# A change to a kernel

A Trainium2 kernel in raw Bass. Each change is traced through the code before it is run; then its result is given, and at the end why.

## The inputs

From the reference program:

~~~python
D_MODEL = 1024
BATCH = 1
SEQ = 256
DEPTH = 1
D_MIX = D_MODEL
D_POOL = D_MIX // 2
POOL_WINDOWS = (2, 4, 8, 16)
N_POOL_GROUPS = len(POOL_WINDOWS)
POOL_GROUP = D_POOL // N_POOL_GROUPS
D_ATTN = D_MIX - D_POOL
HEAD_DIM = 64
N_HEADS = D_ATTN // HEAD_DIM
DILATED_PATTERNS = ((128, 1), (512, 4), (2048, 16))
Q_BLOCK = 128
N_EXPERTS = 32
TOP_K = 4
D_EXPERT = D_MODEL
SWIGLU_LIMIT = 7.0
SWIGLU_ALPHA = 1.702
EPS = 1e-5
NEG_INF = -1e30
kernel_name = 'hybrid_pool_dilated_attn_moe'
_drawn_inputs = setup_inputs
def setup_inputs(seed: int = 0) -> dict:
    key = jax.random.key(seed)
    ks = jax.random.split(key, 14)
    f32 = jnp.float32
    d_in = D_POOL + 3 * D_ATTN
    nrm = lambda k, shape, scale: jax.random.normal(k, shape, f32) * scale
    return {
        'x': nrm(ks[0], (BATCH, SEQ, D_MODEL), 1.0),
        'g_mix': 1.0 + nrm(ks[1], (DEPTH, D_MODEL), 0.02),
        'w_in': nrm(ks[2], (DEPTH, D_MODEL, d_in), D_MODEL ** -0.5),
        'w_pool': nrm(ks[3], (DEPTH, N_POOL_GROUPS, POOL_GROUP, POOL_GROUP), POOL_GROUP ** -0.5),
        'pool_scale': 1.0 + nrm(ks[4], (DEPTH, D_POOL), 0.02),
        'w_out': nrm(ks[5], (DEPTH, D_MIX, D_MODEL), D_MIX ** -0.5),
        'g_ffn': 1.0 + nrm(ks[6], (DEPTH, D_MODEL), 0.02),
        'w_router': nrm(ks[7], (DEPTH, D_MODEL, N_EXPERTS), D_MODEL ** -0.5),
        'b_router': nrm(ks[8], (DEPTH, N_EXPERTS), 0.01),
        'w_gu': nrm(ks[9], (DEPTH, N_EXPERTS, D_MODEL, 2 * D_EXPERT), D_MODEL ** -0.5),
        'b_gu': nrm(ks[10], (DEPTH, N_EXPERTS, 2 * D_EXPERT), 0.01),
        'w_down': nrm(ks[11], (DEPTH, N_EXPERTS, D_EXPERT, D_MODEL), D_EXPERT ** -0.5),
        'b_down': nrm(ks[12], (DEPTH, N_EXPERTS, D_MODEL), 0.01),
        'g_final': 1.0 + nrm(ks[13], (D_MODEL,), 0.02),
    }
def setup_inputs(seed=0):
    import zlib
    import numpy as np
    out = dict(_drawn_inputs(seed))
    spreads = {}
    factors = {'b_gu': 8.0, 'b_down': 8.0, 'g_final': 2.745}
    for name, (base, spread) in spreads.items():
        noise = np.random.default_rng([zlib.crc32(name.encode()), seed]).standard_normal(out[name].shape)
        drawn = base * np.exp(spread * noise) if base else spread * noise
        out[name] = __import__('jax').numpy.asarray(drawn.astype(out[name].dtype))
    for name, factor in factors.items():
        out[name] = (out[name] * factor).astype(out[name].dtype)
    return out
~~~

## The kernel

This version passes the check below. Parts that the changes do not touch are left out, as marked.

~~~python
from contextlib import ExitStack
import concourse.bass as bass
import numpy as np
from concourse import mybir
F32 = mybir.dt.float32
F32R = mybir.dt.float32r
I32 = mybir.dt.int32
U32 = mybir.dt.uint32
ALU = mybir.AluOpType
ACT = mybir.ActivationFunctionType
AX = mybir.AxisListType
P = 128
T, D = 256, 1024
TT = T // P
DC = D // P
DP = 512
DA = 512
H, HD = 8, 64
WINDOWS = (2, 4, 8, 16)
PATTERNS = ((128, 1), (512, 4), (2048, 16))
E, K, FE = 32, 4, 1024
LIMIT, ALPHA, EPS = 7.0, 1.702, 1e-5
NEG = -1e30
SLOTS = 64
PAD = 16
# ... lines 26 to 39 stand in the diff
def constants():
    c = np.zeros((P, N_CONST), np.float32)
    def put(name, a):
        lo, hi = _AT[name]
        c[:a.shape[0], lo:hi] = a
    r = np.arange(P)
# ... lines 46 to 59 stand in the diff
                 w_gu, b_gu, w_down, b_down, g_final, consts, out):
    KB = 1024
    with ExitStack() as ctx:
        def sem(name):
            return ctx.enter_context(nc.semaphore(name))
# ... lines 65 to 67 left out
        def at(name, shape, dt, off):
            size = 4
            for s in shape[1:]:
                size *= s
            assert off + size <= arena_bytes, (name, off, size)
# ... lines 73 to 127 stand in the diff
            for s in shape[1:]:
                size *= s
            top[0] += (size + 31) // 32 * 32
            return at(name, shape, dt, top[0] - (size + 31) // 32 * 32)
# ... lines 132 to 146 stand in the diff
        i8 = small("i8", [P, TT, 8], U32)
        i4 = small("i4", [P, TT, K])
        nv1 = small("nv1", [P, TT])
# ... lines 150 to 164 left out
        ps = ctx.enter_context(nc.psum_tensor("ps", [P, 8, 512], F32))
# ... lines 166 to 168 left out
        def c_(name, rows=P):
            lo, hi = _AT[name]
            return cst[0:rows, lo:hi]
        def bc(ap, *dims):
            return ap.broadcast_to(list(dims))
# ... lines 174 to 180 stand in the diff
        out_weighted, out_ready = sem("out_weighted"), [sem(f"out_ready{t}") for t in range(TT)]
        stored = sem("stored")
        squares, inv_ready, rstd_ready, scaled = sem("squares"), sem("inv_ready"), sem("rstd_ready"), sem("scaled")
# ... lines 184 to 202 stand in the diff
            sem("top_ready"), sem("exp4_done"), sem("mask_ready"), sem("ranked"), sem("comb_ready"),
            sem("comb_turned"))
        rounds_ready, ysc_zeroed, dispT_zeroed, comb2_zeroed = (
            sem("rounds_ready"), sem("ysc_zeroed"), sem("dispT_zeroed"), sem("comb2_zeroed"))
        unit_used = sem("unit_used")
        bias_turned, biasT_ready, bias_added = sem("bias_turned"), sem("biasT_ready"), sem("bias_added")
        gu_copied, outputs_ready = sem("gu_copied"), sem("outputs_ready")
        gu_turned, gate_clipped, up_clipped = sem("gu_turned"), sem("gate_clipped"), sem("up_clipped")
        sig_done, gsig_done, act_ready = sem("sig_done"), sem("gsig_done"), sem("act_ready")
        disp_ready, gated_ready, gathered, xT_ready = (
            sem("disp_ready"), sem("gated_ready"), sem("gathered"), sem("xT_ready"))
        pair_copied, disp_turned, dispT_ready = sem("pair_copied"), sem("disp_turned"), sem("dispT_ready")
        scattered, added, pair_taken = sem("scattered"), sem("added"), sem("pair_taken")
# ... lines 216 to 220 left out
        def buffer(half, k):
            return (half * ITER_U + PRE_U + k) % RAW
# ... lines 223 to 239 stand in the diff
                else:
                    u = first - GU_U
# ... lines 242 to 265 stand in the diff
            def iteration(j, half, last):
                i = j * 2 + half
                a = pair_of(i) * 2
                nxt = pair_of(i + 1) * 2
                for k in range(EARLY, ITER_U + (0 if last else EARLY)):
# ... lines 271 to 273 left out
                    sp.wait_ge(unit_used, i * ITER_U + PRE_U + at_ - RAW + 1)
# ... lines 275 to 293 left out
        def _(pool):
            steps = [0]
            def link(ins):
                steps[0] += 1
                ins.then_inc(pool_step, 1)
                pool.wait_ge(pool_step, steps[0])
# ... lines 300 to 314 left out
            pool.tensor_tensor(mixT[:, 4:8, :], mixT[:, 4:8, :], uT[:, :, PAD:W], ALU.subtract).then_inc(pooled_ready, 1)
            pool.wait_ge(attended, 2)
            pool.memset(ysc[:, 0, :], 0.0).then_inc(ysc_zeroed, 1)
            pool.wait_ge(projected, 3)
            pool.memset(comb2[:], 0.0).then_inc(comb2_zeroed, 1)
            pool.memset(dispT[:, 1, :, :], 0.0).then_inc(dispT_zeroed, 1)
            pool.wait_ge(scaled, 2 * TT)
            pool.memset(ysc[:, 1, :], 0.0).then_inc(ysc_zeroed, 1)
            pool.wait_ge(rounds_ready, 1)
            last_pair = pool.snap(pool.value_load(further[0:1, 0:1], min_val=0, max_val=T // SLOTS - 1) * PAIRS + (PAIRS - 1))
            pool.wait_ge(gfin_loaded, 16)
            pool.wait_ge(added, last_pair * 4 + 6 + TT)
            pool.tensor_tensor(outs[:, 0, :], acc[:, 0, :], gfin[:], ALU.mult).then_inc(out_weighted, 1)
        @block.scalar
        def _(act):
# ... lines 330 to 386 stand in the diff
            def turned_scaled(t):
                act.wait_ge(h2_turned, 2 * t + 1)
                for c in range(4):
                    ins = act.activation(h2T[:, c, t * P:(t + 1) * P], ps[:, 4 + 2 * t, c * P:(c + 1) * P], ACT.Copy,
                                         scale=vecT[:, DC + 4 + c:DC + 5 + c])
                ins.then_inc(h2T_act, 1)
            def root(t):
                act.wait_ge(inv_ready, t + 2)
                act.activation(rs[:, t:t + 1], inv[:, t:t + 1], ACT.Sqrt).then_inc(rstd_ready, 1)
            sum_squares(0)
            turned_scaled(0)
            root(0)
# ... lines 399 to 409 stand in the diff
                               ps[:, M[job], :], ACT.Copy).then_inc(xT_ready, 1)
            def gu_copy(e, half, used):
# ... lines 412 to 414 left out
                act.activation(gu[:], ps[:, GU[half]:GU[half] + 2, :].rearrange("p a b -> p (a b)"),
                               ACT.Copy).then_inc(gu_copied, 1)
# ... lines 417 to 431 left out
            def iteration(i, last):
# ... lines 433 to 438 left out
                if not last:
                    gu_copy(i * 2 + 2, 0, used(i, 10))
# ... lines 441 to 447 stand in the diff
                iteration(i, False)
            iteration(last_pair, True)
            for t in range(TT):
                act.wait_ge(added, last_pair * 4 + 6 + TT + 2 * t)
                act.activation(junk3[t][:], acc[:, t, :], ACT.Square, accum_out=ssq[:, t:t + 1]).then_inc(squares, 1)
            for t in range(TT):
                act.wait_ge(inv_ready, 4 + t)
                act.activation(rs[:, t:t + 1], inv[:, t:t + 1], ACT.Sqrt).then_inc(rstd_ready, 1)
            act.wait_ge(rstd_ready, 4)
            act.wait_ge(out_weighted, 1)
            act.activation(outs[:, 0, :], outs[:, 0, :], ACT.Copy, scale=rs[:, 0:1]).then_inc(out_ready[0], 1)
        @block.vector
        def _(dve):
            steps = [0]
            def link(ins):
# ... lines 463 to 518 stand in the diff
                                ps[:, 4 + n % 4, :]).then_inc(prT_dve, 1)
# ... lines 520 to 546 left out
            def normalise(t):
                dve.wait_ge(rstd_ready, t + 2)
                dve.scalar_tensor_tensor(out=h2[:, t, :], in0=acc[:, t, :], scalar=rs[:, t:t + 1], in1=gffn[:],
                                         op0=ALU.mult, op1=ALU.mult).then_inc(scaled, 1)
            def top(t):
                dve.wait_ge(logits, t + 1)
                link(dve.scalar_tensor_tensor(out=lg[:, t, :], in0=ps[:, t, 0:E], scalar=rs[:, t:t + 1],
                                              in1=brt[:], op0=ALU.mult, op1=ALU.add))
                link(dve.max(v8[:, t, :], lg[:, t, :]))
                link(dve.max_index(i8[:, t, :], v8[:, t, :], lg[:, t, :]))
            add_mixer(0, 0, 2, 1).then_inc(added, 1)
# ... lines 558 to 563 stand in the diff
            add_mixer(1, 1, 2, 3).then_inc(added, 1)
# ... lines 565 to 569 left out
            dve.tensor_scalar(nv1[:], v8[:, :, 0], -1.0, None, ALU.mult).then_inc(top_ready, 1)
# ... lines 571 to 616 left out
            link(dve.tensor_scalar(over[:], c_("limits"), most[:, 0:1], None, ALU.is_lt))
# ... lines 618 to 677 left out
            dve.wait_ge(rstd_ready, 5)
            dve.tensor_scalar(outs[:, 1, :], outs[:, 1, :], rs[:, 1:2], None, ALU.mult).then_inc(out_ready[1], 1)
        @block.tensor
        def _(pe):
            def mm(out_, lhsT, rhs, start=True, stop=True, shared=False):
                return pe.matmul(out_, lhsT, rhs, start=start, stop=stop, skip_group_check=shared)
# ... lines 684 to 741 stand in the diff
                    rows = slice((h % 2) * HD, (h % 2 + 1) * HD)
                    per = 512 // keys
# ... lines 744 to 778 stand in the diff
                    out_ = ps[:, bank + h // 4, (h % 4) * (HD + 1):(h % 4 + 1) * (HD + 1)]
                    for kb in range(tile + 1):
# ... lines 781 to 802 stand in the diff
            project(0, 1, range(4, DC)).then_inc(projected, 1)
            project(1, 0, range(4, DC)).then_inc(projected, 1)
# ... lines 805 to 828 left out
            for m in range(DC):
                for h in range(2):
                    col = 2 * m + h
                    src = bgu[:, h * FE:(h + 1) * FE].rearrange("e (u q r) -> e u r q", q=P, r=4)[:, m // 4, m % 4, :]
# ... lines 833 to 850 left out
            def gu_unit(half, c, s, value):
# ... lines 852 to 854 left out
                for b in range(2):
# ... lines 856 to 862 stand in the diff
                pe.wait_ge(raw_loaded[s], value)
                for r in range(4):
                    m = 4 * u + r
# ... lines 866 to 872 stand in the diff
                for m in range(DC):
                    ins = pe.transpose(ps[:, M[m // 4], (m % 4) * P:(m % 4 + 1) * P],
                                       gu[:].rearrange("p (u q r) -> p u r q", q=P, r=4)[:, m // 4, m % 4, :], c_("ident"))
                ins.then_inc(gu_turned, 1)
            def scatter(t):
                for h in range(2):
                    rows = slice(h * SLOTS, (h + 1) * SLOTS)
                    for a in range(2):
                        ins = mm(ps[:, M[h], :], dispT[rows, a, t, :], ysc[rows, a, :], start=a == 0, stop=a == 1)
                    ins.then_inc(scattered, 1)
            pe.wait_ge(disp_ready, 1)
            pe.wait_ge(scaled, 2 * TT)
            gather(0)
            gather(1)
            for c in range(DC):
                pe.wait_ge(xT_ready, c // 4 + 1)
# ... lines 889 to 973 left out
~~~

## The check

Each version is built for the chip and then run in the instruction-level simulator with its race detector on. The run must end, and the outputs must be finite and agree with the reference within bounds. A version can fail by a data race, a semaphore race, a deadlock, NaN or inf, wrong values, a read of memory that it has not written, or a refusal by the build. The simulator fills memory that was never written with NaN and refuses most reads of bytes that still belong to an earlier tile.

## Change 1, to the kernel above

~~~diff
--- before.py
+++ after.py
@@ -26,14 +26,16 @@
 N_IN = DP + 3 * DA
 UW = 2048
 RAW = 8
+PLACE = (4, 5, 2, 3, 6, 7, 0, 1)
+HALF = N_IN // 2
 GU_U, DN_U = 4, 2
 EARLY = RAW - GU_U
 ITER_U = 2 * (GU_U + DN_U)
 PRE_U = GU_U
 PAIRS = E // 2
 _AT, _n = {}, 0
-for _name, _w in (("ident", P), ("earlier", P), ("ones", P), ("stack", SLOTS), ("slots", SLOTS), ("experts", E),
-                  ("limits", 4), ("count0", P), ("count1", 2 * P), ("invcount", 4 * PAD)):
+for _name, _w in (("ident", P), ("earlier", P), ("ones", P), ("slots", SLOTS), ("experts", E),
+                  ("limits", 4), ("lncount0", P), ("lncount1", 2 * P), ("invcount", 4 * PAD)):
     _AT[_name] = (_n, _n + _w)
     _n += _w
 N_CONST = _n
@@ -46,14 +48,14 @@
     put("ident", np.eye(P))
     put("earlier", r[:, None] < r[None, :])
     put("ones", np.ones((P, P)))
-    put("stack", np.concatenate([np.eye(SLOTS)] * 2))
     put("slots", np.tile(np.arange(SLOTS), (P, 1)))
     put("experts", np.tile(np.arange(E), (P, 1)))
     put("limits", np.tile([SLOTS, 2 * SLOTS, 3 * SLOTS, T], (P, 1)))
     diff = np.arange(T)[:, None] - np.arange(T)[None, :]
     seen = sum(((diff >= 0) & (diff % d == 0) & (diff // d <= w // d)).astype(np.float32) for w, d in PATTERNS)
-    put("count0", seen[:P, :P])
-    put("count1", seen[P:])
+    lncount = np.where(seen > 0, np.log(np.maximum(seen, 1)), NEG)
+    put("lncount0", lncount[:P, :P])
+    put("lncount1", lncount[P:])
     put("invcount", np.tile(np.concatenate([1.0 / np.minimum(np.arange(PAD) + 1.0, w) for w in WINDOWS]), (P, 1)))
     return c
 def hybrid_layer(nc, x, g_mix, w_in, w_pool, pool_scale, w_out, g_ffn, w_router, b_router,
@@ -73,55 +75,51 @@
             return nc.alloc_sbuf_tensor_at(name, shape, dt, offset=base + off)
         W = PAD + T
         raw = at("raw", [P, RAW, 2, UW], F32, 0)
-        acc = at("acc", [P, TT, D], F32, 144 * KB)
-        h2 = at("h2", [P, TT, D], F32, 152 * KB)
-        xT = at("xT", [P, DC, 2, SLOTS], F32, 160 * KB)
-        gu = at("gu", [P, FE], F32, 164 * KB)
-        gate = at("gate", [P, DC, SLOTS], F32, 168 * KB)
-        lin = at("lin", [P, DC, SLOTS], F32, 170 * KB)
-        sig = at("sig", [P, DC, SLOTS], F32, 172 * KB)
-        actT = at("actT", [P, 2, DC, SLOTS], F32, 176 * KB)
-        biased = at("biased", [P, DC, 2, SLOTS], F32, 180 * KB)
-        ysc = at("ysc", [P, 2, 512], F32, 184 * KB)
-        disp = at("disp", [P, TT, 2, SLOTS], F32, 189 * KB)
-        gated = at("gated", [P, TT, 2, 2, SLOTS], F32, 190 * KB)
-        dispT = at("dispT", [P, 2, TT, P], F32, 192 * KB)
-        comb2 = at("comb2", [P, TT, P], F32, 194 * KB)
-        biasT = at("biasT", [P, 2 * DC, E], F32, 195 * KB)
+        acc = at("acc", [P, TT, D], F32, 160 * KB)
+        xT = at("xT", [P, DC, 2, SLOTS], F32, 136 * KB)
+        gu = at("gu", [P, FE], F32, 140 * KB)
+        gate = at("gate", [P, DC, SLOTS], F32, 144 * KB)
+        lin = at("lin", [P, DC, SLOTS], F32, 146 * KB)
+        sig = at("sig", [P, DC, SLOTS], F32, 148 * KB)
+        actT = at("actT", [P, 2, DC, SLOTS], F32, 150 * KB)
+        biased = at("biased", [P, DC, 2, SLOTS], F32, 154 * KB)
+        dispT = at("dispT", [P, 2, TT, P], F32, 158 * KB)
+        ysc = at("ysc", [P, 2, 512], F32, 176 * KB)
+        biasT = at("biasT", [P, 2 * DC, E], F32, 180 * KB)
+        comb2 = at("comb2", [P, TT, P], F32, 182 * KB)
+        h2 = at("h2", [P, TT, D], F32, 184 * KB)
+        disp = at("disp", [P, TT, 2, SLOTS], F32, 192 * KB + 256)
+        gated = at("gated", [P, TT, 2, 2, SLOTS], F32, 193 * KB + 256)
         gfin = at("gfin", [P, D], F32, 128 * KB)
-        outs = at("outs", [P, TT, D], F32, 132 * KB)
-        junk3 = [at(f"junk3{t}", [P, D], F32, (152 + 4 * t) * KB) for t in range(TT)]
-        win = at("win", [P, DC, N_IN], F32, 0)
-        wsp = [at(f"wsp{n}", [P, 2, UW], F32R, off * KB) for n, off in enumerate((64, 80))]
-        hTh = at("hTh", [P, DC, T], F32R, 96 * KB)
-        hTl = at("hTl", [P, DC, T], F32R, 104 * KB)
-        wout = at("wout", [P, DC, D], F32, 112 * KB)
-        qT = at("qT", [P, 4, T], F32, 64 * KB)
-        kT = at("kT", [P, 4, T], F32, 68 * KB)
-        xr = at("xr", [P, TT, D], F32, 152 * KB)
-        sm1 = at("sm1", [P, H, 2 * P], F32, 152 * KB)
-        junk2 = [at(f"junk2{t}", [P, D], F32, (152 + 4 * t) * KB) for t in range(TT)]
-        junk = [at(f"junk{t}", [P, D], F32, (160 + 4 * t) * KB) for t in range(TT)]
-        pr1 = at("pr1", [P, H, 2 * P], F32, 160 * KB)
-        h2T = at("h2T", [P, DC, T], F32, 160 * KB)
-        sm0 = at("sm0", [P, H, P], F32, 168 * KB)
-        yat = at("yat", [P, TT, DA], F32, 168 * KB)
-        onehot = at("onehot", [P, TT, K, E], F32, 168 * KB)
-        weighted = at("weighted", [P, TT, K, E], F32, 169 * KB)
-        wpool = at("wpool", [P, 4, P], F32, 172 * KB)
-        neg0 = at("neg0", [P, P], F32, 174 * KB)
-        neg1 = at("neg1", [P, 2 * P], F32, 174 * KB + 512)
-        vecs = at("vecs", [2 * DC + 4, P], F32, 175 * KB + 512)
-        pr0 = at("pr0", [P, H, P], F32, 172 * KB)
-        gffn = at("gffn", [P, D], F32, 172 * KB)
-        uT = at("uT", [P, 4, W], F32, 176 * KB)
-        wsA = at("wsA", [P, 4, W], F32, 176 * KB + 16 * W)
-        wsB = at("wsB", [P, 4, W], F32, 176 * KB + 32 * W)
-        assert 48 * W <= 13 * KB
-        prT = at("prT", [P, 3 * H, P], F32, 176 * KB)
-        bgu = at("bgu", [E, 2 * FE], F32, 176 * KB)
-        mixT = at("mixT", [P, DC, T], F32, 189 * KB)
+        outs = at("outs", [P, TT, D], F32, 168 * KB)
+        junk3 = [at(f"junk3{t}", [P, D], F32, (184 + 4 * t) * KB) for t in range(TT)]
+        win = at("win", [P, 2, DC, HALF], F32, 0)
+        winl = at("winl", [P, 2, DC, HALF], F32R, 0)
+        winh = at("winh", [P, 2, DC, HALF], F32R, 64 * KB)
+        wout = at("wout", [P, DC, D], F32, 128 * KB)
+        hTh = at("hTh", [P, DC, T], F32R, 168 * KB)
+        hTl = at("hTl", [P, DC, T], F32R, 176 * KB)
+        junk = [at(f"junk{t}", [P, D], F32, (128 + 4 * t) * KB) for t in range(TT)]
+        diag = at("diag", [P, TT, P], F32, 136 * KB)
+        vecs = at("vecs", [2 * DC + 4, P], F32, 137 * KB)
+        mixT = at("mixT", [P, DC, T], F32, 0)
+        wsA = at("wsA", [P, 4, W], F32, 8 * KB)
+        wsB = at("wsB", [P, 4, W], F32, 8 * KB + 16 * W)
+        sm1 = at("sm1", [P, H, 2 * P], F32, 16 * KB + 512)
+        yat = at("yat", [P, TT, DA], F32, 16 * KB + 512)
+        sm0 = at("sm0", [P, H, P], F32, 24 * KB + 512)
+        wpool = at("wpool", [P, 4, P], F32, 28 * KB + 512)
+        uT = at("uT", [P, 4, W], F32, 184 * KB)
+        qT = at("qT", [P, 4, T], F32, 188 * KB + 256)
+        kT = at("kT", [P, 4, T], F32, 192 * KB + 256)
+        gffn = at("gffn", [P, D], F32, 192 * KB + 256)
         vau = at("vau", [P, TT, H, HD + 1], F32, 197 * KB)
+        prT = at("prT", [P, 3 * H, P], F32, 168 * KB)
+        bgu = at("bgu", [E, 2 * FE], F32, 168 * KB)
+        junk2 = [at(f"junk2{t}", [P, D], F32, (184 + 4 * t) * KB) for t in range(TT)]
+        h2T = at("h2T", [P, DC, T], F32, 128 * KB)
+        onehot = at("onehot", [P, TT, K, E], F32, 154 * KB)
+        weighted = at("weighted", [P, TT, K, E], F32, 155 * KB)
         top = [0]
         def small(name, shape, dt=F32):
             size = 4
@@ -132,15 +130,17 @@
         top[0] = 197 * KB + 4 * TT * H * (HD + 1)
         cst = small("cst", [P, N_CONST])
         wrt = small("wrt", [P, DC, E])
+        rsb = small("rsb", [P, T])
         brt = small("brt", [P, E])
         vecT = small("vecT", [P, 2 * DC + 4])
         ssq = small("ssq", [P, TT])
         inv = small("inv", [P, TT])
         rs = small("rs", [P, TT])
+        rsq = small("rsq", [P, TT])
         mxs = small("mxs", [P, 2, H])
         nmx = small("nmx", [P, 2, H])
         rden = small("rden", [P, 2, H])
-        scrap = small("scrap", [P, 1])
+        scrap = small("scrap", [P, 8])
         top[0] = 197 * KB
         lg = small("lg", [P, TT, E])
         v8 = small("v8", [P, TT, 8])
@@ -174,7 +174,8 @@
         x_loaded = [sem(f"x_loaded{t}") for t in range(TT)]
         raw_loaded = [sem(f"raw_loaded{s}") for s in range(RAW)]
         win_loaded = [sem(f"win_loaded{c}") for c in range(DC)]
-        const_loaded, vec_loaded, wout_loaded = sem("const_loaded"), sem("vec_loaded"), sem("wout_loaded")
+        ident_loaded, const_loaded, vec_loaded, wout_loaded = (
+            sem("ident_loaded"), sem("const_loaded"), sem("vec_loaded"), sem("wout_loaded"))
         wpool_loaded, router_loaded = sem("wpool_loaded"), sem("router_loaded")
         bgu_loaded, bdown_loaded = sem("bgu_loaded"), sem("bdown_loaded")
         gffn_loaded, gfin_loaded = sem("gffn_loaded"), sem("gfin_loaded")
@@ -184,19 +185,20 @@
         dve_step, pool_step = sem("dve_step"), sem("pool_step")
         vec_turned, vec_ready = sem("vec_turned"), sem("vec_ready")
         x_turned, hTh_ready, hTl_ready = sem("x_turned"), sem("hTh_ready"), sem("hTl_ready")
-        win_high, win_low, ymix_dve = sem("win_high"), sem("win_low"), sem("ymix_dve")
-        u_summed, qk_summed = sem("u_summed"), sem("qk_summed")
+        win_high, win_low, ymix_dve = (
+            [sem(f"win_high{h}") for h in range(2)], [sem(f"win_low{h}") for h in range(2)], sem("ymix_dve"))
+        diag_ready, rsb_turned, rsb_ready = sem("diag_ready"), sem("rsb_turned"), sem("rsb_ready")
+        q_summed, u_summed, k_summed = sem("q_summed"), sem("u_summed"), sem("k_summed")
         win_used, q_ready, k_ready, u_ready, v_ready = (
             sem("win_used"), sem("q_ready"), sem("k_ready"), sem("u_ready"), sem("v_ready"))
         windows_summed, means_ready = sem("windows_summed"), sem("means_ready")
         pads_ready, pooled_ready, ypool_done, ypool_ready = (
             sem("pads_ready"), sem("pooled_ready"), sem("ypool_done"), sem("ypool_ready"))
-        scores, masked, max_ready, exp_done, probs = (
-            sem("scores"), sem("masked"), sem("max_ready"), sem("exp_done"), sem("probs"))
+        scores, masked, max_ready, exp_done = sem("scores"), sem("masked"), sem("max_ready"), sem("exp_done")
         probs_turned, prT_act, prT_dve, attended, yat_ready, yat_turned, ymix_ready = (
             sem("probs_turned"), sem("prT_act"), sem("prT_dve"), sem("attended"), sem("yat_ready"),
             sem("yat_turned"), sem("ymix_ready"))
-        half_projected, half_added = sem("half_projected"), sem("half_added")
+        half_added = sem("half_added")
         projected, h2_turned, h2T_act, h2T_dve, logits = (
             sem("projected"), sem("h2_turned"), sem("h2T_act"), sem("h2T_dve"), sem("logits"))
         top_ready, exp4_done, mask_ready, ranked, comb_ready, comb_turned = (
@@ -223,17 +225,21 @@
         block = ctx.enter_context(nc.Block())
         @block.sync
         def _(sp):
+            sp.dma_start(cst[:, 0:P], consts[:, 0:P]).then_inc(ident_loaded, 16)
             for t in range(TT):
                 sp.dma_start(acc[:, t, :], x[0, t * P:(t + 1) * P, :]).then_inc(x_loaded[t], 16)
-            sp.dma_start(cst[:], consts).then_inc(const_loaded, 16)
             for c in range(DC):
-                sp.dma_start(win[:, c, :], w_in[0, c * P:(c + 1) * P, :]).then_inc(win_loaded[c], 16)
-            sp.dma_start(wpool[:], w_pool[0].rearrange("g c d -> c g d")).then_inc(wpool_loaded, 16)
-            sp.dma_start(wout[:], w_out[0].rearrange("(c p) n -> p c n", p=P)).then_inc(wout_loaded, 16)
+                sp.dma_start(win[:, :, c, :], w_in[0, c * P:(c + 1) * P, :].rearrange("p (h n) -> p h n", h=2)).then_inc(
+                    win_loaded[c], 16)
+                if c == 1:
+                    sp.dma_start(cst[:, P:N_CONST], consts[:, P:N_CONST]).then_inc(const_loaded, 16)
             sp.dma_start(wrt[:], w_router[0].rearrange("(c p) e -> p c e", p=P)).then_inc(router_loaded, 16)
             sp.dma_start(brt[:], b_router.broadcast_to([P, E])).then_inc(router_loaded, 16)
+            sp.wait_ge(rsb_turned, 1)
+            sp.wait_ge(squares, 2)
+            sp.dma_start(wout[:], w_out[0].rearrange("(c p) n -> p c n", p=P)).then_inc(wout_loaded, 16)
             def load(e, first, s):
-                dst = raw[:, s].rearrange("p r n -> p (r n)")
+                dst = raw[:, PLACE[s]].rearrange("p r n -> p (r n)")
                 if first < GU_U:
                     src = w_gu[0, bass.ds(e, 1), 2 * first * P:2 * (first + 1) * P, :].rearrange(
                         "a (p r) n -> p (a r n)", r=2)
@@ -242,24 +248,26 @@
                     src = w_down[0, bass.ds(e, 1), 4 * u * P:4 * (u + 1) * P, :].rearrange(
                         "a (p r) n -> p (a r n)", r=4)
                 sp.dma_start(dst, src).then_inc(raw_loaded[s], 16)
-            for c in range(PRE_U):
-                sp.wait_ge(win_low, 2 * c + 2)
-                load(0, c, c)
-            sp.wait_ge(win_used, DC)
+            sp.wait_ge(u_summed, 1)
+            load(0, 0, 0)
+            load(0, 1, 1)
+            sp.dma_start(wpool[:], w_pool[0].rearrange("g c d -> c g d")).then_inc(wpool_loaded, 16)
+            sp.wait_ge(win_used, 1)
+            load(0, 2, 2)
+            load(0, 3, 3)
+            load(1, 0, 4)
             load(1, 1, 5)
-            load(1, 2, 6)
             sp.wait_ge(scores, 2)
-            load(1, 0, 4)
-            sp.wait_ge(probs_turned, 6)
             sp.dma_start(gffn[:], g_ffn.broadcast_to([P, D])).then_inc(gffn_loaded, 16)
-            sp.wait_ge(half_projected, 1)
-            load(1, 3, 7)
             sp.wait_ge(attended, 2)
             sp.dma_start(bgu[:], b_gu[0]).then_inc(bgu_loaded, 16)
             sp.wait_ge(ysc_zeroed, 1)
             for h in range(2):
                 sp.dma_start(ysc[h * SLOTS:h * SLOTS + E, 0, :], b_down[0, :, h * 512:(h + 1) * 512]).then_inc(bdown_loaded, 16)
             sp.wait_ge(projected, 3)
+            load(1, 2, 6)
+            load(1, 3, 7)
+            sp.wait_ge(logits, 2)
             sp.dma_start(gfin[:], g_final.rearrange("(a n) -> a n", a=1).broadcast_to([P, D])).then_inc(gfin_loaded, 16)
             sp.wait_ge(rounds_ready, 1)
             last_two = sp.snap(sp.value_load(further[0:1, 0:1], min_val=0, max_val=T // SLOTS - 1) * (PAIRS // 2) + (PAIRS // 2 - 1))
@@ -330,57 +338,68 @@
             act.dma_start(vecs[0:DC, :], g_mix.rearrange("a (c p) -> (a c) p", p=P)).then_inc(vec_loaded, 16)
             act.dma_start(vecs[DC:DC + 4, :], pool_scale.rearrange("a (c p) -> (a c) p", p=P)).then_inc(vec_loaded, 16)
             act.dma_start(vecs[DC + 4:2 * DC + 4, :], g_ffn.rearrange("a (c p) -> (a c) p", p=P)).then_inc(vec_loaded, 16)
-            act.wait_ge(const_loaded, 16)
-            act.activation(scrap[:], c_("ones")[:, 0:1], ACT.Sqrt)
-            for t in range(TT):
-                act.wait_ge(x_loaded[t], 16)
-            for t in range(TT):
-                act.activation(junk[t][:], acc[:, t, :], ACT.Square, accum_out=ssq[:, t:t + 1]).then_inc(squares, 1)
-            act.wait_ge(inv_ready, 1)
-            act.activation(rs[:], inv[:], ACT.Sqrt).then_inc(rstd_ready, 1)
-            def win_part(c):
-                act.wait_ge(win_loaded[c], 16)
-                if c >= 2:
-                    act.wait_ge(win_used, c - 1)
-                act.activation(wsp[c % 2][:, 0, :], win[:, c, :], ACT.Copy).then_inc(win_high, 1)
-            win_part(0)
-            act.wait_ge(vec_ready, 1)
-            for b in range(4):
+            act.wait_ge(ident_loaded, 16)
+            act.activation(scrap[:, 0:1], c_("ident")[:, 0:1], ACT.Sqrt)
+            def win_part(h, c):
+                if h == 0:
+                    act.wait_ge(win_loaded[c], 16)
+                act.activation(winh[:, h, c, :], win[:, h, c, :], ACT.Copy).then_inc(win_high[h], 1)
+            def turned_high(b):
                 act.wait_ge(x_turned, b + 1)
                 for c in (2 * b, 2 * b + 1):
                     ins = act.activation(hTh[:, c, :], ps[:, b, (c % 2) * T:(c % 2 + 1) * T], ACT.Copy,
                                          scale=vecT[:, c:c + 1])
                 ins.then_inc(hTh_ready, 1)
-            for c in range(1, DC):
-                win_part(c)
-            act.wait_ge(u_summed, 1)
-            act.activation(uT[:, :, PAD:W], ps[:, 4:6, :].rearrange("p a (b t) -> p (a b) t", b=2),
-                           ACT.Copy).then_inc(u_ready, 1)
-            act.wait_ge(qk_summed, 1)
-            act.activation(qT[:].rearrange("p c t -> p (c t)"), ps[:, 0:2, :].rearrange("p a b -> p (a b)"),
+            act.wait_ge(vec_ready, 1)
+            turned_high(0)
+            win_part(0, 0)
+            turned_high(1)
+            turned_high(2)
+            turned_high(3)
+            win_part(0, 1)
+            for t in range(TT):
+                act.wait_ge(x_loaded[t], 16)
+                act.activation(junk[t][:], acc[:, t, :], ACT.Square, accum_out=ssq[:, t:t + 1]).then_inc(squares, 1)
+            win_part(1, 0)
+            win_part(0, 2)
+            act.wait_ge(inv_ready, 1)
+            act.activation(rs[:], inv[:], ACT.Sqrt).then_inc(rstd_ready, 1)
+            win_part(1, 1)
+            for c in range(3, DC):
+                win_part(0, c)
+                win_part(1, c - 1)
+            win_part(1, DC - 1)
+            act.activation(scrap[:, 1:2], c_("ident")[:, 0:1], ACT.Exp)
+            act.wait_ge(q_summed, 1)
+            act.activation(qT[:].rearrange("p c t -> p (c t)"), ps[:, 6:8, :].rearrange("p a b -> p (a b)"),
                            ACT.Copy).then_inc(q_ready, 1)
-            def exps(tile, pr, sm):
+            def exps(tile, sm):
                 act.wait_ge(max_ready, tile + 1)
                 for s in range(H):
-                    ins = act.activation(pr[:, s, :], sm[:, s, :], ACT.Exp, bias=nmx[:, tile, s:s + 1])
+                    ins = act.activation(sm[:, s, :], sm[:, s, :], ACT.Exp, bias=nmx[:, tile, s:s + 1])
                 ins.then_inc(exp_done, 1)
             act.wait_ge(windows_summed, 1)
             for g, w in enumerate(WINDOWS):
                 ins = act.activation(mixT[:, 4 + g, PAD:T], (wsA, wsB)[g % 2][:, g, 2 * PAD:W], ACT.Copy, scale=1.0 / w)
             ins.then_inc(means_ready, 1)
-            exps(0, pr1, sm1)
-            act.wait_ge(ypool_done, 1)
-            for g in range(4):
-                ins = act.activation(mixT[:, g, :], ps[:, 6 + g // 2, (g % 2) * T:(g % 2 + 1) * T], ACT.Copy,
-                                     scale=vecT[:, DC + g:DC + g + 1])
-            ins.then_inc(ypool_ready, 1)
-            exps(1, pr0, sm0)
+            exps(0, sm1)
+            exps(1, sm0)
+            act.wait_ge(win_used, 1)
+            act.activation(vau[:, 1, :, 0:HD], ps[:, 3, :].rearrange("p (h d) -> p h d", h=H), ACT.Copy,
+                           scale=rs[:, 1:2]).then_inc(v_ready, 1)
             for n in (0, 2, 4):
                 act.wait_ge(probs_turned, n + 1)
                 act.activation(prT[:, 4 * n:4 * n + 4, :].rearrange("p a b -> p (a b)"), ps[:, 4 + n % 4, :],
                                ACT.Copy).then_inc(prT_act, 1)
+                if n == 2:
+                    act.wait_ge(ypool_done, 1)
+                    for g in range(4):
+                        ins = act.activation(mixT[:, g, :], ps[:, g // 2, (g % 2) * T:(g % 2 + 1) * T], ACT.Copy,
+                                             scale=vecT[:, DC + g:DC + g + 1])
+                    ins.then_inc(ypool_ready, 1)
             act.wait_ge(yat_turned, 1)
             act.activation(mixT[:, 4:6, :].rearrange("p a b -> p (a b)"), ps[:, 6, :], ACT.Copy).then_inc(ymix_ready, 1)
+            act.activation(scrap[:, 2:3], c_("ident")[:, 0:1], ACT.Sqrt)
             def sum_squares(t):
                 act.wait_ge(added, 1 + t)
                 act.activation(junk2[t][:], acc[:, t, :], ACT.Square, accum_out=ssq[:, t:t + 1]).then_inc(squares, 1)
@@ -399,11 +418,12 @@
             turned_scaled(1)
             sum_squares(1)
             root(1)
-            act.activation(scrap[:], c_("ones")[:, 0:1], ACT.Exp)
+            act.activation(scrap[:, 3:4], c_("ones")[:, 0:1], ACT.Exp)
             act.wait_ge(top_ready, 1)
             for t in range(TT):
                 act.activation(e4[:, t, :], v8[:, t, 0:K], ACT.Exp, bias=nv1[:, t:t + 1],
                                accum_out=s4[:, t:t + 1]).then_inc(exp4_done, 1)
+            act.activation(scrap[:, 4:5], c_("ident")[:, 0:1], ACT.Sigmoid)
             def gather_copy(job, count):
                 act.wait_ge(gathered, count)
                 act.activation(xT[:, 4 * job:4 * job + 4].rearrange("p c e s -> p (c e s)"),
@@ -441,7 +461,7 @@
                     sigmoid(i * 2 + 2)
                     y_copy(i, 1, used(i, 12))
                 else:
-                    act.activation(scrap[:], c_("ones")[:, 0:1], ACT.Sqrt)
+                    act.activation(scrap[:, 5:6], c_("ones")[:, 0:1], ACT.Sqrt)
                     act.wait_ge(unit_used, used(i, ITER_U - GU_U))
                     act.activation(ysc[0:SLOTS, 1, :], ps[0:SLOTS, Y[1], :], ACT.Copy).then_inc(outputs_ready, 1)
             with act.Fori(0, last_pair) as i:
@@ -463,56 +483,67 @@
                 steps[0] += 1
                 ins.then_inc(dve_step, 1)
                 dve.wait_ge(dve_step, steps[0])
-            dve.wait_ge(const_loaded, 16)
-            dve.tensor_scalar(neg0[:], c_("count0"), 0.0, NEG, ALU.is_equal, ALU.mult)
-            link(dve.tensor_scalar(neg1[:], c_("count1"), 0.0, NEG, ALU.is_equal, ALU.mult))
-            dve.wait_ge(squares, 2)
-            link(dve.tensor_scalar(inv[:], ssq[:], 1.0 / D, EPS, ALU.mult, ALU.add))
-            dve.reciprocal(inv[:], inv[:]).then_inc(inv_ready, 1)
-            dve.wait_ge(rstd_ready, 1)
-            for t in range(TT):
-                dve.tensor_scalar(xr[:, t, :], acc[:, t, :], rs[:, t:t + 1], None, ALU.mult).then_inc(scaled, 1)
             dve.wait_ge(vec_turned, 1)
             dve.tensor_copy(vecT[:], ps[:, 7, 0:2 * DC + 4]).then_inc(vec_ready, 1)
             dve.wait_ge(vec_ready, 1)
-            def win_rest(c):
-                dve.wait_ge(win_high, c + 1)
-                dve.tensor_tensor(wsp[c % 2][:, 1, :], win[:, c, :], wsp[c % 2][:, 0, :].bitcast(F32),
-                                  ALU.subtract).then_inc(win_low, 1)
-            win_rest(0)
-            for b in range(4):
+            def win_rest(h, c):
+                dve.wait_ge(win_high[h], c + 1)
+                dve.tensor_tensor(winl[:, h, c, :], win[:, h, c, :], winh[:, h, c, :].bitcast(F32),
+                                  ALU.subtract).then_inc(win_low[h], 1)
+            def turned_low(b):
                 dve.wait_ge(hTh_ready, b + 1)
                 for c in (2 * b, 2 * b + 1):
                     ins = dve.scalar_tensor_tensor(
                         out=hTl[:, c, :], in0=ps[:, b, (c % 2) * T:(c % 2 + 1) * T], scalar=vecT[:, c:c + 1],
                         in1=hTh[:, c, :].bitcast(F32), op0=ALU.mult, op1=ALU.subtract)
                 ins.then_inc(hTl_ready, 1)
-            for c in range(1, DC):
-                win_rest(c)
-            dve.wait_ge(qk_summed, 1)
-            dve.tensor_copy(kT[:].rearrange("p c t -> p (c t)"),
-                            ps[:, 2:4, :].rearrange("p a b -> p (a b)")).then_inc(k_ready, 1)
-            dve.wait_ge(win_used, DC)
+            turned_low(0)
+            win_rest(0, 0)
+            turned_low(1)
+            turned_low(2)
+            turned_low(3)
+            win_rest(0, 1)
+            dve.wait_ge(squares, 2)
+            link(dve.tensor_scalar(inv[:], ssq[:], 1.0 / D, EPS, ALU.mult, ALU.add))
+            dve.reciprocal(inv[:], inv[:]).then_inc(inv_ready, 1)
+            win_rest(1, 0)
+            win_rest(0, 2)
+            dve.wait_ge(rstd_ready, 1)
+            dve.tensor_scalar(rsq[:], rs[:], HD ** -0.5, None, ALU.mult)
             for t in range(TT):
-                ins = dve.tensor_copy(vau[:, t, :, 0:HD], ps[:, 6 + t, :].rearrange("p (h d) -> p h d", h=H))
-            ins.then_inc(v_ready, 1)
-            def mask_and_max(n, sm, bank, neg, keys):
+                ins = dve.tensor_scalar(diag[:, t, :], c_("ident"), rs[:, t:t + 1], None, ALU.mult)
+            ins.then_inc(diag_ready, 1)
+            win_rest(1, 1)
+            for c in range(3, DC):
+                win_rest(0, c)
+                if c == 5:
+                    dve.wait_ge(rsb_turned, 1)
+                    dve.tensor_copy(rsb[:], ps[:, 2, 0:T]).then_inc(rsb_ready, 1)
+                win_rest(1, c - 1)
+            win_rest(1, DC - 1)
+            def by_rstd(out_, bank):
+                return dve.tensor_tensor(out_, ps[:, bank:bank + 2, :].rearrange("p a (b t) -> p (a b) t", b=2),
+                                         bc(rsb[:].rearrange("p (a t) -> p a t", a=1), P, 4, T), ALU.mult)
+            dve.wait_ge(rsb_ready, 1)
+            dve.wait_ge(u_summed, 1)
+            by_rstd(uT[:, :, PAD:W], 4).then_inc(u_ready, 1)
+            dve.wait_ge(k_summed, 1)
+            by_rstd(kT[:], 0).then_inc(k_ready, 1)
+            def mask_and_max(n, sm, bank, lncount, keys):
                 dve.wait_ge(scores, n + 1)
                 dve.scalar_tensor_tensor(
                     out=sm[:], in0=ps[:, bank:bank + H * keys // 512, :].rearrange("p a (b k) -> p (a b) k", k=keys),
-                    scalar=HD ** -0.5, in1=bc(neg[:].rearrange("p (a k) -> p a k", a=1), P, H, keys),
+                    scalar=rsq[:, 1 - n:2 - n], in1=bc(c_(lncount).rearrange("p (a k) -> p a k", a=1), P, H, keys),
                     op0=ALU.mult, op1=ALU.add).then_inc(masked, 1)
                 dve.wait_ge(masked, n + 1)
                 link(dve.tensor_reduce(mxs[:, n, :], sm[:], AX.X, ALU.max))
                 dve.tensor_scalar(nmx[:, n, :], mxs[:, n, :], -1.0, None, ALU.mult).then_inc(max_ready, 1)
-            def times_count(n, pr, count, keys):
-                dve.wait_ge(exp_done, n + 1)
-                dve.tensor_tensor(pr[:], pr[:], bc(c_(count).rearrange("p (a k) -> p a k", a=1), P, H, keys),
-                                  ALU.mult).then_inc(probs, 1)
-            mask_and_max(0, sm1, 0, neg1, 2 * P)
-            mask_and_max(1, sm0, 4, neg0, P)
-            times_count(0, pr1, "count1", 2 * P)
-            times_count(1, pr0, "count0", P)
+            dve.wait_ge(const_loaded, 16)
+            mask_and_max(0, sm1, 4, "lncount1", 2 * P)
+            mask_and_max(1, sm0, 0, "lncount0", P)
+            dve.wait_ge(win_used, 1)
+            dve.tensor_scalar(vau[:, 0, :, 0:HD], ps[:, 2, :].rearrange("p (h d) -> p h d", h=H), rs[:, 0:1], None,
+                              ALU.mult).then_inc(v_ready, 1)
             for n in (1, 3, 5):
                 dve.wait_ge(probs_turned, n + 1)
                 dve.tensor_copy(prT[:, 4 * n:4 * n + 4, :].rearrange("p a b -> p (a b)"),
@@ -558,6 +589,7 @@
             add_mixer(1, 0, 1, 2).then_inc(half_added, 1)
             dve.wait_ge(gffn_loaded, 16)
             dve.wait_ge(router_loaded, 32)
+            dve.wait_ge(const_loaded, 16)
             turned_scaled(0)
             inverse_tile(0, 2)
             normalise(0)
@@ -684,58 +716,55 @@
             def stay_awake(n, bank=3):
                 for _ in range(n):
                     mm(ps[:, bank, :], c_("ident"), cst[:, 0:512])
-            pe.wait_ge(const_loaded, 16)
-            stay_awake(2)
+            pe.wait_ge(ident_loaded, 16)
+            for _ in range(8):
+                mm(ps[:, 4, 0:P], c_("ident"), c_("ident"))
             pe.wait_ge(vec_loaded, 48)
             pe.transpose(ps[:, 7, 0:2 * DC + 4], vecs[:], c_("ident", 2 * DC + 4)[:, 0:2 * DC + 4]).then_inc(vec_turned, 1)
-            def turn(src, done):
-                for c in range(DC):
-                    for t in range(TT):
-                        ins = pe.transpose(ps[:, c // 2, (c % 2) * T + t * P:(c % 2) * T + (t + 1) * P],
-                                           src[:, t, c * P:(c + 1) * P], c_("ident"))
-                    if c % 2:
-                        ins.then_inc(done, 1)
-            pe.wait_ge(scaled, 2)
-            turn(xr, x_turned)
-            def by_channel(c, bank, column):
-                wh, wl = wsp[c % 2][:, 0, :], wsp[c % 2][:, 1, :]
+            for t in range(TT):
+                pe.wait_ge(x_loaded[t], 16)
+            for c in range(DC):
+                for t in range(TT):
+                    ins = pe.transpose(ps[:, c // 2, (c % 2) * T + t * P:(c % 2) * T + (t + 1) * P],
+                                       acc[:, t, c * P:(c + 1) * P], c_("ident"))
+                if c % 2:
+                    ins.then_inc(x_turned, 1)
+            def by_channel(c, bank, h, column):
                 first, last = c == 0, c == DC - 1
                 for j in range(4):
                     o = ps[:, bank + j // 2, (j % 2) * T:(j % 2 + 1) * T]
                     cols = slice(column + j * P, column + (j + 1) * P)
-                    mm(o, wh[:, cols], hTh[:, c, :], start=first and j % 2 == 0, stop=False, shared=True)
-                    mm(o, wh[:, cols], hTl[:, c, :], start=False, stop=False, shared=True)
-                    ins = mm(o, wl[:, cols], hTh[:, c, :], start=False, stop=last, shared=True)
+                    mm(o, winh[:, h, c, cols], hTh[:, c, :], start=first and j % 2 == 0, stop=False, shared=True)
+                    mm(o, winh[:, h, c, cols], hTl[:, c, :], start=False, stop=False, shared=True)
+                    ins = mm(o, winl[:, h, c, cols], hTh[:, c, :], start=False, stop=last, shared=True)
                 return ins
-            def by_token(c):
-                wh, wl = wsp[c % 2][:, 0, :], wsp[c % 2][:, 1, :]
+            def by_token(c, h, column):
                 first, last = c == 0, c == DC - 1
                 for t in range(TT):
-                    o, cols, tok = ps[:, 6 + t, :], slice(DP + 2 * DA, N_IN), slice(t * P, (t + 1) * P)
-                    mm(o, hTh[:, c, tok], wh[:, cols], start=first, stop=False)
-                    mm(o, hTh[:, c, tok], wl[:, cols], start=False, stop=False)
-                    ins = mm(o, hTl[:, c, tok], wh[:, cols], start=False, stop=last)
+                    o, cols, tok = ps[:, 2 + t, :], slice(column, column + DA), slice(t * P, (t + 1) * P)
+                    mm(o, hTh[:, c, tok], winh[:, h, c, cols], start=first, stop=False)
+                    mm(o, hTh[:, c, tok], winl[:, h, c, cols], start=False, stop=False)
+                    ins = mm(o, hTl[:, c, tok], winh[:, h, c, cols], start=False, stop=last)
                 return ins
+            pe.wait_ge(vec_ready, 1)
             for c in range(DC):
-                if c < 2:
-                    pe.wait_ge(hTl_ready, 1)
-                pe.wait_ge(win_low, c + 1)
-                u = by_channel(c, 4, 0)
-                if c == 0:
-                    pe.wait_ge(vec_ready, 1)
-                    by_token(c)
-                    pe.wait_ge(hTl_ready, 4)
-                by_channel(c, 0, DP)
-                qk = by_channel(c, 2, DP + DA)
-                if c == DC - 1:
-                    u.then_inc(u_summed, 1)
-                    qk.then_inc(qk_summed, 1)
-                (by_token(c) if c else qk).then_inc(win_used, 1)
-            pe.wait_ge(q_ready, 1)
-            pe.wait_ge(k_ready, 1)
-            for n, (bank, keys) in enumerate(((0, 2 * P), (4, P))):
-                if n == 1:
-                    pe.wait_ge(u_ready, 1)
+                pe.wait_ge(hTl_ready, c // 2 + 1)
+                pe.wait_ge(win_low[0], c + 1)
+                q = by_channel(c, 6, 0, DP)
+                u = by_channel(c, 4, 0, 0)
+                if c == 2:
+                    pe.wait_ge(const_loaded, 16)
+                    pe.wait_ge(diag_ready, 1)
+                    for t in range(TT):
+                        ins = mm(ps[:, 2, t * P:(t + 1) * P], c_("ones"), diag[:, t, :])
+                    ins.then_inc(rsb_turned, 1)
+            q.then_inc(q_summed, 1)
+            u.then_inc(u_summed, 1)
+            for c in range(DC):
+                pe.wait_ge(win_low[1], c + 1)
+                k = by_channel(c, 0, 1, 0)
+            k.then_inc(k_summed, 1)
+            def score(n, bank, keys):
                 tile = 1 - n
                 for h in range(H):
                     s = (h % 2) * 4 + h // 2
@@ -744,35 +773,40 @@
                     ins = mm(ps[:, bank + s // per, (s % per) * keys:(s % per + 1) * keys],
                              qT[rows, h // 2, tile * P:(tile + 1) * P], kT[rows, h // 2, 0:keys])
                 ins.then_inc(scores, 1)
-            pe.wait_ge(pooled_ready, 1)
-            pe.wait_ge(wpool_loaded, 16)
-            pe.wait_ge(v_ready, 1)
-            for g in range(4):
-                ins = mm(ps[:, 6 + g // 2, (g % 2) * T:(g % 2 + 1) * T], wpool[:, g, :], mixT[:, 4 + g, :])
-            ins.then_inc(ypool_done, 1)
+            pe.wait_ge(rsb_ready, 1)
+            for c in range(DC):
+                if c == 2:
+                    pe.wait_ge(q_ready, 1)
+                    pe.wait_ge(u_ready, 1)
+                    pe.wait_ge(k_ready, 1)
+                    score(0, 4, 2 * P)
+                    score(1, 0, P)
+                v = by_token(c, 1, DA)
+            v.then_inc(win_used, 1)
             def project(t, n, chunks):
                 for c in chunks:
                     ins = mm(ps[:, 2 * t + n, :], mixT[:, c, t * P:(t + 1) * P],
                              wout[:, c, n * 512:(n + 1) * 512], start=c == 0, stop=c == DC - 1)
                 return ins
-            pe.wait_ge(ypool_ready, 1)
-            pe.wait_ge(wout_loaded, 16)
-            pe.wait_ge(masked, 1)
-            project(0, 0, range(4))
-            project(0, 1, range(4))
-            pe.wait_ge(probs, 1)
-            pe.wait_ge(masked, 2)
-            for n in range(6):
-                if n == 4:
-                    project(1, 0, range(2))
-                    pe.wait_ge(probs, 2)
-                    pe.wait_ge(prT_act, 1)
-                if n == 5:
-                    pe.wait_ge(prT_dve, 1)
+            def turn_probs(n):
                 for j in range(4):
-                    src = pr0[:, 4 * (n - 4) + j, :] if n >= 4 else pr1[:, 2 * n + j // 2, (j % 2) * P:(j % 2 + 1) * P]
+                    src = sm0[:, 4 * (n - 4) + j, :] if n >= 4 else sm1[:, 2 * n + j // 2, (j % 2) * P:(j % 2 + 1) * P]
                     ins = pe.transpose(ps[:, 4 + n % 4, j * P:(j + 1) * P], src, c_("ident"))
                 ins.then_inc(probs_turned, 1)
+            pe.wait_ge(exp_done, 1)
+            for n in range(4):
+                turn_probs(n)
+            pe.wait_ge(pooled_ready, 1)
+            pe.wait_ge(wpool_loaded, 16)
+            pe.wait_ge(masked, 2)
+            for g in range(4):
+                ins = mm(ps[:, g // 2, (g % 2) * T:(g % 2 + 1) * T], wpool[:, g, :], mixT[:, 4 + g, :])
+            ins.then_inc(ypool_done, 1)
+            pe.wait_ge(exp_done, 2)
+            pe.wait_ge(prT_act, 1)
+            turn_probs(4)
+            pe.wait_ge(prT_dve, 1)
+            turn_probs(5)
             def attend(tile, bank):
                 for h in range(H):
                     s = (h % 2) * 4 + h // 2
@@ -781,22 +815,26 @@
                         src = 2 * s + kb if tile else 2 * H + s
                         ins = mm(out_, prT[:, src, :], vau[:, kb, h, :], start=kb == 0, stop=kb == tile)
                 ins.then_inc(attended, 1)
-            project(1, 0, range(2, 4))
             pe.wait_ge(prT_act, 2)
             pe.wait_ge(prT_dve, 2)
             pe.wait_ge(pads_ready, 2)
+            pe.wait_ge(v_ready, 2)
             attend(1, 6)
             pe.wait_ge(prT_act, 3)
             pe.wait_ge(prT_dve, 3)
             attend(0, 4)
-            project(1, 1, range(2))
+            pe.wait_ge(ypool_ready, 1)
+            pe.wait_ge(wout_loaded, 16)
+            project(0, 0, range(4))
+            project(0, 1, range(4))
             pe.wait_ge(yat_ready, 2)
             for j in range(4):
                 for t in range(TT):
                     ins = pe.transpose(ps[:, 6 + j // 2, (j % 2) * T + t * P:(j % 2) * T + (t + 1) * P],
                                        yat[:, t, j * P:(j + 1) * P], c_("ident"))
             ins.then_inc(yat_turned, 1)
-            project(1, 1, range(2, 4)).then_inc(half_projected, 1)
+            project(1, 0, range(4))
+            project(1, 1, range(4))
             pe.wait_ge(ymix_ready, 1)
             pe.wait_ge(ymix_dve, 1)
             project(0, 0, range(4, DC))
@@ -856,7 +894,7 @@
                     for h in range(2):
                         col = h * FE + b * 512
                         ins = mm(ps[h * SLOTS:(h + 1) * SLOTS, GU[half] + b, :], xT[:, c, half, :],
-                                 raw[:, s, r, col:col + 512], start=c == 0, stop=c == DC - 1)
+                                 raw[:, PLACE[s], r, col:col + 512], start=c == 0, stop=c == DC - 1)
                 if r == 1:
                     ins.then_inc(unit_used, 1)
             def down_unit(half, u, s, value):
@@ -866,7 +904,7 @@
                     for h in range(2):
                         col = r % 2 * D + h * 512
                         ins = mm(ps[h * SLOTS:(h + 1) * SLOTS, Y[half], :], actT[:, half, m, :],
-                                 raw[:, s, r // 2, col:col + 512], start=m == 0, stop=m == DC - 1)
+                                 raw[:, PLACE[s], r // 2, col:col + 512], start=m == 0, stop=m == DC - 1)
                 ins.then_inc(unit_used, 1)
             def turn_gu(e):
                 pe.wait_ge(gu_copied, e + 1)
~~~

### Trace

1. Hunks in order.
- Constants: `PLACE` and `HALF` = 1024 added; "stack" dropped; `count0`/`count1` become `lncount0`/`lncount1`.
- Arena: nearly every buffer moves. `win`, `winh` and `winl` are split by half; `xr`, `wsp`, `pr0`, `pr1`, `neg0` and `neg1` go.
- Smalls: `rsb`, `rsq` and a wider `scrap` are added.
- Semaphores: `ident_loaded`, `diag_ready`, `rsb_turned`, `rsb_ready`, `q_summed` and `k_summed` are new; `win_high`/`win_low` become per half; `probs` and `half_projected` go.
- sync: new load order through `PLACE`.
- scalar: new weight splits, `vau` and `ypool` copies, `scrap` columns.
- vector: the `xr` scaling goes; `diag`, `rsb`, `by_rstd` and log-count masking come in.
- tensor: raw `acc` is transposed, the projection loops change, banks are reassigned, `raw` is indexed by `PLACE`.

2. Weight bytes. `win` is 2*8*1024*4 = 64 KiB at 0. Half 0 is 0–32 KiB (u, q), half 1 is 32–64 KiB (k, v); `winh` is 64–128 KiB. `winl` covers the same bytes as `win`, written by `dve.tensor_tensor(winl[:, h, c, :], win[:, h, c, :], winh...)` after `dve.wait_ge(win_high[h], c + 1)`. Operands overlap exactly, element on element, and ACT's read of `win` is complete by that wait. In place is sound here.

3. Do expert loads overwrite live weights? `load(0, 0, 0)` and `load(0, 1, 1)` go to places 4 and 5, 64–96 KiB, which is `winh` half 0, after `u_summed`. In each trip `u` follows `q`, so at c = 7 both are finished. Slots 2–5 go to places 2, 3, 6, 7 (32–64 and 96–128 KiB) after `win_used`, which the last `by_token` raises. Slots 6 and 7 go to 0–32 KiB (`mixT`, `sm1`, `sm0`, `wpool`) after `projected` 3. The waits cover them.

4. PSUM at the start. `vecs` is turned into bank 7, the tokens into 0–3, the warm-up into bank 4. q opens banks 6–7 after `pe.wait_ge(vec_ready, 1)`; u opens 4–5. At c = 2 PE writes bank 2 with only `hTl_ready` 2 awaited, while `turned_low(2)` reads bank 2. But `pe.wait_ge(diag_ready, 1)` also stands there. On DVE the diag instructions follow `turned_low(3)` in a queue that the Trainium skill's TensorE page calls strict FIFO for VectorE. ACT's read is covered by the `hTh_ready` wait inside `turned_low`. That closes bank 2.

5. Scores: n = 0 takes 8*256 floats = banks 4–7, freed by `q_ready` and `u_ready`; n = 1 takes banks 0–1, freed by `k_ready`. v accumulates in 2–3, bank 2 freed by `rsb_ready`. Probability turns use banks 4–7 after `exp_done` 1, and `exps` waits on `max_ready`, itself behind `masked`. Turns 4 and 5 wait for `prT_act` 1 and `prT_dve` 1. `ypool` in banks 0–1 waits `masked` 2; `project(0, ...)` there waits `ypool_ready`. `project(1, ...)` in banks 2–3 stands behind `v_ready` 2. Consistent.

6. Values: q is left raw and its row factor arrives as `rsq[:, 1 - n:2 - n]`; k and u are scaled by `rsb`, made from `ones`ᵀ·`diag`; v is scaled per token by `rs`. exp(score + ln count) equals count times exp(score), and masked entries are -1e30. The algebra holds.

7. Constants: does DVE read `lncount` before it lands? `dve.wait_ge(const_loaded, 16)` precedes `mask_and_max`. `diag` reads `ident`, covered through `vec_turned`, since PE waited on `ident_loaded`.

8. Later aliases. `wout` (128–160 KiB) covers `junk`, `diag` and `vecs`; its load waits `rsb_turned` and `squares` 2, and PE turned `vecs` earlier. `h2T` (128–136) covers `wout` chunks 0 and 1, read only by the `range(4)` projections that precede `projected` 1. `gffn` covers `kT` and is loaded after `scores` 2. `prT` covers `hTh`, whose last reader precedes the turns on PE. No conflict among the printed lines.

9. Space: `cst` is 932 columns, 3,728 bytes, padded 3,744, against 4,000 before (996 columns). Smalls after `vau` start at 201,728 + 4,160 = 205,888. Adding 3,744 + 1,024 + 1,024 + 128 + 96 + 4*32 + 3*64 + 32 gives 212,256 bytes. The Trainium skill's SBUF page gives about 208 KiB usable, 212,992 bytes. `arena_bytes` and `base` are in left-out lines, so this fits on that figure without being confirmed.

10. Waits and increments that go with the removed `xr` block. Before, `dve.tensor_scalar(xr[:, t, :], ...).then_inc(scaled, 1)` ran for t = 0, 1: two increments. `normalise(t)`, ending in `op0=ALU.mult, op1=ALU.mult).then_inc(scaled, 1)`, adds one per tile: two more. The old total was 4 = 2*TT. The new version deletes the first pair; the loop that takes their place raises `diag_ready` instead.

11. Did the waiters change? PE's early `pe.wait_ge(scaled, 2)` is removed with its turn. Two others are outside every hunk and remain: Pool's `pool.wait_ge(scaled, 2 * TT)` before `pool.memset(ysc[:, 1, :], 0.0)`, and PE's `pe.wait_ge(scaled, 2 * TT)` before `gather(0)`. Each needs 4.

12. Run it: `normalise(0)` brings `scaled` to 1 and the second tile brings it to 2. No added line increments `scaled`. Could a left-out unchanged line supply two? The old count reached exactly 4 from the printed increments, and 4 was the value meant to mark both `h2` tiles finished. An extra hidden pair would have made that old wait pass without them. The printed code points to a final value of 2.

13. Consequence: PE stops ahead of `gather(0)`, so `gathered` never rises and ACT stops in its gather copy. Pool stops before its second `ysc` memset and never reaches `added`. The expert loop cannot proceed, and the stores wait for ever. No timing alters the count.

14. Ranking: the missing `scaled` increments are certain on every schedule, given the printed lines. The bank and alias reuse earlier closes through named waits; the remaining doubt is hidden lines and the arena limit at build. The forecast is a hang, with PE and Pool at `scaled` 4 while the count stays at 2.

Verdict before the run: it deadlocks (chance of passing: 4 in 100).

### Result

The version deadlocked.

~~~text
DeadlockException: Deadlock detected!
simulate(): machine quiescent with 47 timeline(s) still parked — deadlock:
  core 0 I-1763: parked on SemWait { wait: SyncWait { sync_type: semaphore, id: 135, ant_name: Some("scaled"), wait_mode: sem_ge_imm, wait_value: Some(4), wait_reg: None }, receive_overhead_ns: 29 }
  core 0 I-2614: parked on SemWait { wait: SyncWait { sync_type: semaphore, id: 192, ant_name: Some("unit_used"), wait_mode: sem_ge_reg, wait_value: None, wait_reg: Some("SP_tmp_190") }, receive_overhead_ns: 0 }
  core 0 I-521: parked on SemWait { wait: SyncWait { sync_type: semaphore, id: 135, ant_name: Some("scaled"), wait_mode: sem_ge_imm, wait_value: Some(4), wait_reg: None }, receive_overhead_ns: 35 }
[cut]
~~~

## Trying a fix

Steps 10 to 13 found this fault: I-1763 and I-521, parked on `scaled` with wait_value 4, match the Pool and PE waits for `2 * TT`, while the count ends at 2. Both must ask for `TT`; restoring increments would mark no `h2` tile.

~~~diff
--- before.py
+++ after.py
@@ -327,5 +327,5 @@
             pool.memset(comb2[:], 0.0).then_inc(comb2_zeroed, 1)
             pool.memset(dispT[:, 1, :, :], 0.0).then_inc(dispT_zeroed, 1)
-            pool.wait_ge(scaled, 2 * TT)
+            pool.wait_ge(scaled, TT)
             pool.memset(ysc[:, 1, :], 0.0).then_inc(ysc_zeroed, 1)
             pool.wait_ge(rounds_ready, 1)
@@ -920,5 +920,5 @@
                     ins.then_inc(scattered, 1)
             pe.wait_ge(disp_ready, 1)
-            pe.wait_ge(scaled, 2 * TT)
+            pe.wait_ge(scaled, TT)
             gather(0)
             gather(1)
~~~

With `TT` both waits are met exactly when the two `normalise` calls have finished, so `gather(0)` reads complete `h2` tiles and Pool reaches its second `ysc` memset. No buffer or count is added. The risk is a hidden waiter on `scaled`, since the message is cut, or a fault in the expert loop that the hang hid, such as an alias of the new arena. The printed waits cover the aliases, so a pass is likely. Chance of passing: 88 in 100.

The patched version passed the check.

The pass confirms that `TT` at both waits cures the hang, and the check found no second fault behind it; the patched version was not run on a chip. No order is added and nothing of the change is given up: each wait still stands for both `h2` tiles. The two hunks ran together, so neither is proven alone. The forecast's hidden waiter on `scaled` was a guess at left-out lines. No other printed wait on `scaled` needs mending.

## Why change 1 failed

The deciding rule comes from the code: a wait for at least a count is met only if the increments left in the program reach that count. Before the change the two `xr` increments, together with the two of `normalise`, brought `scaled` to the 4 that both waits ask for. A chip would hang as well: the Trainium skill's page on debugging hangs lists unsatisfiable semaphore waits as a cause.

The trace in hindsight. The forecast was right, by the right cause. Steps 10 to 12 decided it and hold: two increments removed, two left, two waits still at 4. The hang at those waits settles the doubt whether left-out lines supply the two missing increments.

Step 9 left the arena limit open because `arena_bytes` and `base` are not printed; the simulator started, so the build accepted the layout. Step 8's reuse of memory rested on printed lines alone, and the patched version, which differs from the failing one only in the two waits, ran it without a report from the checker.

To carry over. When a change removes an instruction that increments a semaphore, recount that semaphore's remaining increments and compare them with every wait on it, including waits on other engines that no hunk touches.
